# A change to a kernel

A Trainium2 kernel in raw Bass. Each change is traced through the code before it is run; then its result is given, and at the end why.

## The inputs

From the reference program:

~~~python
D_MODEL = 1024
BATCH = 1
SEQ = 256
DEPTH = 1
HEAD_DIM = 64
N_Q_HEADS = D_MODEL // HEAD_DIM
N_KV_HEADS = N_Q_HEADS // 4
Q_PER_KV = N_Q_HEADS // N_KV_HEADS
ATTN_WIDTH = N_Q_HEADS * HEAD_DIM
KV_WIDTH = N_KV_HEADS * HEAD_DIM
WINDOW = 128
ATTN_BLOCK = 128
ROPE_THETA = 10000.0
CONV_WIDTH = D_MODEL
CONV_KERNEL = 3
N_BRANCH = 2
IN_WIDTH = ATTN_WIDTH + 2 * KV_WIDTH + 3 * CONV_WIDTH + N_BRANCH * D_MODEL
N_EXPERTS = 32
TOP_K = 4
D_FF = D_MODEL
SWIGLU_LIMIT = 7.0
SWIGLU_ALPHA = 1.702
MOE_BLOCK = 128
RMS_EPS = 1e-5
kernel_name = "hybrid_swa_shortconv_moe_block"
_drawn_inputs = setup_inputs
def setup_inputs(seed: int = 0) -> dict:
    key = jax.random.key(seed)
    ks = jax.random.split(key, 20)
    f32 = jnp.float32
    nrm = lambda k, shape, s: jax.random.normal(k, shape, f32) * s
    L = DEPTH
    return {
        "x": nrm(ks[0], (BATCH, SEQ, D_MODEL), 1.0),
        "g_mix": 1.0 + nrm(ks[1], (L, D_MODEL), 0.02),
        "w_in": nrm(ks[2], (L, D_MODEL, IN_WIDTH), D_MODEL ** -0.5),
        "b_in": nrm(ks[3], (L, IN_WIDTH), 0.02),
        "sinks": nrm(ks[4], (L, N_Q_HEADS), 0.5),
        "w_conv": nrm(ks[5], (L, CONV_KERNEL, CONV_WIDTH), CONV_KERNEL ** -0.5),
        "w_attn_o": nrm(ks[6], (L, ATTN_WIDTH, D_MODEL), ATTN_WIDTH ** -0.5),
        "w_conv_o": nrm(ks[7], (L, CONV_WIDTH, D_MODEL), CONV_WIDTH ** -0.5),
        "w_out": nrm(ks[8], (L, D_MODEL, D_MODEL), D_MODEL ** -0.5),
        "g_ffn": 1.0 + nrm(ks[9], (L, D_MODEL), 0.02),
        "w_router": nrm(ks[10], (L, D_MODEL, N_EXPERTS), D_MODEL ** -0.5),
        "b_router": nrm(ks[11], (L, N_EXPERTS), 0.01),
        "w_gate": nrm(ks[12], (L, N_EXPERTS, D_MODEL, D_FF), D_MODEL ** -0.5),
        "b_gate": nrm(ks[13], (L, N_EXPERTS, D_FF), 0.02),
        "w_up": nrm(ks[14], (L, N_EXPERTS, D_MODEL, D_FF), D_MODEL ** -0.5),
        "b_up": nrm(ks[15], (L, N_EXPERTS, D_FF), 0.02),
        "w_down": nrm(ks[16], (L, N_EXPERTS, D_FF, D_MODEL), D_FF ** -0.5),
        "b_down": nrm(ks[17], (L, N_EXPERTS, D_MODEL), 0.02),
        "g_final": 1.0 + nrm(ks[18], (D_MODEL,), 0.02),
    }
def setup_inputs(seed=0):
    import zlib
    import numpy as np
    out = dict(_drawn_inputs(seed))
    spreads = {}
    factors = {'sinks': 4.911, 'b_gate': 6.776, 'b_up': 8.0, 'b_down': 6.53, 'g_final': 2.902}
    for name, (base, spread) in spreads.items():
        noise = np.random.default_rng([zlib.crc32(name.encode()), seed]).standard_normal(out[name].shape)
        drawn = base * np.exp(spread * noise) if base else spread * noise
        out[name] = __import__('jax').numpy.asarray(drawn.astype(out[name].dtype))
    for name, factor in factors.items():
        out[name] = (out[name] * factor).astype(out[name].dtype)
    return out
~~~

## The kernel

This version passes the check below. Parts that the changes do not touch are left out, as marked.

~~~python
from contextlib import ExitStack
import concourse.bass as bass
import numpy as np
from concourse import mybir
F32 = mybir.dt.float32
F32R = mybir.dt.float32r
BF16 = mybir.dt.bfloat16
I32 = mybir.dt.int32
U32 = mybir.dt.uint32
ALU = mybir.AluOpType
ACT = mybir.ActivationFunctionType
AX = mybir.AxisListType
P = 128
D = 1024
KB = D // P
T = 256
TT = T // P
HD = 64
NQ = D // HD
NKV = NQ // 4
NE = 32
TOPK = 4
EPS = 1e-5
LIMIT, ALPHA = 7.0, 1.702
CW = 64
CAP = 64
NJ = T * TOPK // CAP - 1
NK = T // CAP - 1
NEVER = 999.0
MASKED = -3.0e38
PW = 256
BQ = D // 4
NIN = 6 * NKV + 2
NP1 = NIN + 12
RING1 = 3
RUN = 4
RUNS = KB // RUN
RING = 40 // RUN
AREAS = RUN // 2
PHYS = [5, 2, 9, 3, 4, 1, 0, 6, 7, 8]
EARLY = 5
EP = 3 * RUNS
UNROLL = 5
FREED = (0, 1, 4)
LAST = NE * EP - 1
HALVED = (EP, *(RING + p for p in FREED), LAST - 3, LAST - 2, LAST - 1, LAST)
SSQ0 = 2 + 2 * NKV
RSTD0 = 4
WARM, KEEP_WARM = 3, 1
FIRST_ROWS, FIRST_TURNED = (6, 5), (1, 3)
PAIRS = ((4, 5), (0, 1), (2, 3))
Q_BANKS, C_BANKS = (2, 3), (0, 6)
X_BANKS, B_BANKS, GA_BANKS, GC_BANKS = (1, 2), (0, 6), (1, 2), (0, 7)
assert EP * UNROLL % RING == 0 and NE % UNROLL == 2
C_ID, C_COL, C_FIRST = 0, 128, 136
C_TRI, C_ONE = 136, 264
C_IOTA, C_UP = 392, 456
C_SPENT = 520
C_SEL, C_M0, C_M1 = 520, 552, 680
C_COS, C_SIN = 936, 1192
C_W = C_SPENT + D
def shape_constants():
    c = np.zeros((P, C_W), np.float32)
    p = np.arange(P)
    c[:, C_ID:C_ID + P] = np.eye(P)
    c[:, C_TRI:C_TRI + P] = p[:, None] < p[None, :]
    c[:, C_ONE:C_ONE + P] = 1.0
    c[:, C_M0:C_M0 + P] = np.where(p[None, :] <= p[:, None], 0.0, MASKED)
    dist = p[:, None] + P - np.arange(2 * P)[None, :]
    c[:, C_M1:C_M1 + 2 * P] = np.where((dist >= 0) & (dist < P), 0.0, MASKED)
    c[:, C_IOTA:C_IOTA + CW] = np.where(np.arange(CW) < CAP, np.arange(CW) - NEVER, -5 * T - NEVER)
    half = HD // 2
    inv = np.float32(10000.0) ** (-np.arange(half, dtype=np.float32) / np.float32(half))
    ang = np.arange(T, dtype=np.float32)[None, :] * inv[p % half][:, None]
    c[:, C_COS:C_COS + T] = np.cos(ang)
    c[:, C_SIN:C_SIN + T] = np.sin(ang) * np.where(p % HD < half, -1.0, 1.0)[:, None]
    c[:, C_COL] = p
    c[:, C_UP:C_UP + CW] = np.arange(CW)
    c[:, C_COL + 1] = -0.5
    c[:, C_SEL:C_SEL + NE] = p[:, None] % NE == np.arange(NE)[None, :]
    return c
class Steps:
    def __init__(self, eng, sem):
        self.eng, self.sem, self.n, self.base = eng, sem, 0, 0
    def link(self, ins):
        ins.then_inc(self.sem, 1)
        self.n += 1
        self.eng.wait_ge(self.sem, self.base + self.n)
    def begin_loop(self, i, per_turn):
        self.at, self.per_turn, self.before = self.n, per_turn, self.base
        self.base = self.before + i * per_turn
    def end_loop(self, turns):
        assert self.n - self.at == self.per_turn, (self.n - self.at, self.per_turn)
        self.base = self.before
        self.n = self.at + self.per_turn * turns
def hybrid_block(nc, A, out):
    ctx = ExitStack()
    with ctx:
        def sb(name, shape, dt=F32):
            return ctx.enter_context(nc.sbuf_tensor(name, shape, dt))
        def sem(name):
            return ctx.enter_context(nc.semaphore(name))
# ... lines 103 to 128 left out
        psum = ctx.enter_context(nc.psum_tensor("psum", [P, 8, 512], F32))
        def slot(s):
            return ring[:, s // AREAS, (s % AREAS) * KB * PW:(s % AREAS + 1) * KB * PW]
        def parts(name, at, shape):
            return nc.alloc_sbuf_tensor_at(name, shape, F32R, offset=at)
        def at_slot(s):
            return ring_at + s * KB * PW * 4
# ... lines 136 to 142 left out
        w2 = parts("w2", at_slot(12), [P, 2, 2, 2, KB, P])
        wH, wL = w2[:, :, 0], w2[:, :, 1]
# ... lines 145 to 152 left out
        V = ph1[:, 512:1024].rearrange("p (a c) -> p a c", a=TT)
# ... lines 154 to 165 left out
        S = work[:, 256:512]
# ... lines 167 to 218 left out
        blocks_done = sem("blocks_done")
        low_taken = sem("low_taken")
        q_low, cc_low = sem("q_low"), sem("cc_low")
        wH_ready, first_high = sem("wH_ready"), sem("first_high")
        wL0_ready, wL1_ready = sem("wL0_ready"), sem("wL1_ready")
# ... lines 224 to 235 left out
        x1_turned, xT_ready, logits_ready = sem("x1_turned"), sem("xT_ready"), sem("logits_ready")
        x1_first, x1_first_turned, xT_first = sem("x1_first"), sem("x1_first_turned"), sem("xT_first")
        logits_first = sem("logits_first")
        Gr_ready, rows_ready, xe_turned = sem("Gr_ready"), sem("rows_ready"), sem("xe_turned")
        first_hot, half_gathered = sem("first_hot"), sem("half_gathered")
        rows_half, first_turned = sem("rows_half"), sem("first_turned")
        shifted_ready, topexp_ready, M_ready, ranks_ready = (sem("shifted_ready"), sem("topexp_ready"),
                                                             sem("M_ready"), sem("ranks_ready"))
        nov_ready, wgt_ready, wT_turned, wT_ready = (sem("nov_ready"), sem("wgt_ready"), sem("wT_turned"),
                                                     sem("wT_ready"))
        Gw_ready, gathered, xe_ready, xe_half = sem("Gw_ready"), sem("gathered"), sem("xe_ready"), sem("xe_half")
        gmin_ready, sig_ready, act_ready = sem("gmin_ready"), sem("sig_ready"), sem("act_ready")
        act_turned, aT_ready, S_turned, S_ready, ysb_ready, scattered = (
            sem("act_turned"), sem("aT_ready"), sem("S_turned"), sem("S_ready"), sem("ysb_ready"), sem("scattered"))
        ov_pe, ov_dve = sem("ov_pe"), sem("ov_dve")
        bdn_in = sem("bdn_in")
        gfin_in, x2g_ready, out_done = sem("gfin_in"), sem("x2g_ready"), sem("out_done")
        out_ready = [[sem(f"out_ready{t}{h}") for h in range(2)] for t in range(TT)]
        def pieces(w):
            return w.rearrange("(k p) n -> p k n", p=P)
        w_in, w_ao, w_co, w_o = (pieces(A[n][0]) for n in ("w_in", "w_attn_o", "w_conv_o", "w_out"))
        experts = [A[n].rearrange("l e (p h r) n -> (l e) p h r n", p=P, r=RUN) for n in ("w_gate", "w_up")]
        experts.append(A["w_down"].rearrange("l e (h p r) n -> (l e) p h r n", p=P, r=RUN))
        KCOL, VCOL = D // PW, D // PW + 1
        first = (D + 512) // PW
        CB, CC, CX, GA, GC = (first + 4 * n for n in range(5))
        body_cols = [0, CC, CX, CB, GA, GC]
        def phys(r):
            return PHYS[r]
        def out_bank(i, t):
            n = NIN + 2 * NKV + i
            return n % 3 if t == 0 else {0: 5, NKV - 1: (n + 1) % 3}.get(i, n % 3)
        def first_weights(half):
            ks = slice(4 * half, 4 * half + 4)
            return (wH[:, 0, :, ks, :].rearrange("p m k n -> p k m n"),
                    slot(0).rearrange("p (k m n) -> p k m n", k=KB, m=2)[:, ks])
        def turned(k):
            return psum[:, 0, 0:T] if k == 0 else psum[:, 3 + k // 2, (k % 2) * T:(k % 2 + 1) * T]
        block = ctx.enter_context(nc.Block())
        @block.sync
        def _(sp):
            def load1(s, src):
                sp.dma_start(slot(s).rearrange("p (k n) -> p k n", k=KB), src).then_inc(piece_full[s], 16)
            for t in range(TT):
                sp.dma_start(xres[:, t, :], A["x"][0, t * P:(t + 1) * P, :]).then_inc(x_in[t], 16)
            for half, full in enumerate((first_in, piece_full[0])):
                ks = slice(4 * half, 4 * half + 4)
                sp.dma_start(slot(0).rearrange("p (k n) -> p k n", k=KB)[:, ks],
                             w_in[:, ks, KCOL * PW:(KCOL + 1) * PW]).then_inc(full, 16)
            load1(1, w_in[:, :, VCOL * PW:(VCOL + 1) * PW])
            load1(2, w_in[:, :, 0:PW])
            sp.dma_start(cst[:, C_FIRST:C_W], A["constants"][:, C_FIRST:C_W]).then_inc(rest_in, 16)
            sp.dma_start(bv, A["b_in"][0:1, VCOL * PW:(VCOL + 1) * PW].partition_broadcast(P)).then_inc(small_in, 16)
            sp.dma_start(snk[:, :], A["sinks"][0:1, :].partition_broadcast(P)).then_inc(small_in, 16)
            sp.dma_start(wr[:, :, :], A["w_router"][0].rearrange("(k p) e -> p k e", p=P)).then_inc(small_in, 16)
            sp.dma_start(brt[:, :], A["b_router"][0:1, :].partition_broadcast(P)).then_inc(small_in, 16)
            sp.dma_start(g2k[:, :], A["g_ffn"][0].rearrange("(p k) -> p k", k=KB)).then_inc(small_in, 16)
            def load_run(e, p, r):
                s = phys(p % RING)
                src = experts[r // RUNS][bass.ds(e, 1), :, r % RUNS, :, :]
                sp.dma_start(ring[:, s, :], src.rearrange("a p r n -> p (a r n)")).then_inc(slot_full[s], 16)
            def load_halves(e, p, r, wait):
                s = phys(p % RING)
                src = experts[r // RUNS][e:e + 1, :, r % RUNS, :, :]
                first = half_full[HALVED.index(p)]
                cuts = ((0, 2, first), (2, 4, slot_full[s]))
                if p == LAST:
                    cuts = ((0, 2, first), (2, 3, quarter_full), (3, 4, slot_full[s]))
                if p == RING:
                    cuts = ((0, 1, first), (1, 2, first), (2, 4, slot_full[s]))
                for h, (a, b, full) in enumerate(cuts):
                    wait(h)
                    sp.dma_start(ring[:, s, a * D:b * D], src[:, :, a:b, :].rearrange("a p r n -> p (a r n)")).then_inc(full, 16)
            def slot_split(n):
                sp.wait_ge(wL0_ready, n + (1 - RING1))
                sp.wait_ge(wL1_ready, n + (1 - RING1))
            ahead = [(0, 1), (0, 2), (0, 3), (0, 4), (0, 5), (1, 0)]
            with sp.Fori(0, NKV - 1) as i:
# ... lines 314 to 316 left out
            def place_bias(part):
                if part < 2:
                    sp.wait_ge(bias_cut, part + 1)
                else:
                    sp.wait_ge(bias_rest, 2)
                for quarter in range(4):
                    sp.dma_start(bias3[(2 - part) * NE:(3 - part) * NE, :, quarter * BQ:(quarter + 1) * BQ],
                                 bcut[quarter:P:4, part, :, :]).then_inc(bias_out, 16)
# ... lines 325 to 328 left out
            for nth, src in enumerate(tail):
                if n == NP1 - 2:
                    sp.wait_ge(blocks_done, 2 * (NIN + 2 * NKV - 1))
                    load_run(0, 3, 3)
                if n == NP1 - 1:
                    sp.wait_ge(blocks_done, 2 * (NIN + 2 * NKV))
                    load_run(0, 4, 4)
                if nth == 1:
# ... lines 337 to 351 left out
                if n == NIN + 5:
                    sp.wait_ge(blocks_done, 2 * NIN)
                    load_run(0, 1, 1)
                    sp.wait_ge(o_ready, NKV)
                    sp.wait_ge(zL_ready, NKV)
                    load_run(0, 2, 2)
            def load_expert(e, c, wait):
                for r in range(EP):
                    if isinstance(e, int) and e * EP + r in HALVED:
                        load_halves(e, e * EP + r, r, lambda h: wait(r, h))
                    elif wait(r, phys((c * EP + r) % RING)):
                        load_run(e, c * EP + r, r)
            def expert_turn(it, first):
                for c in range(UNROLL):
                    def wait(r, s):
# ... lines 367 to 380 left out
                        else:
                            for area in range(s * AREAS, (s + 1) * AREAS):
                                if area < RING1:
                                    slot_split(max(n for n in range(NP1) if n % RING1 == area) + RING1)
                                elif area == RING1:
                                    sp.wait_ge(blocks_done, 2 * NIN)
                                else:
                                    sp.wait_ge(blocks_done, 2 * (NP1 - 1 if area < 14 else NP1))
                        return True
                    load_expert(it * UNROLL + c, c, wait)
# ... lines 391 to 416 left out
        def _(pe):
            def bank(b, lo=0, n=512):
                return psum[:, b, lo:lo + n]
            def project_T(b, n, par, src, between=None):
                high, low = src
                for m in range(2):
# ... lines 423 to 425 left out
                    for k in range(KB):
                        for x in (low, high):
                            pe.matmul(bank(b, m * T, T), wH[:, par, m, k, :], x[:, k, :], start=(k == 0 and x is low),
                                      stop=False)
                    pe.wait_ge((wL0_ready, wL1_ready)[m], n + 1)
                    for k in range(KB):
                        mm = pe.matmul(bank(b, m * T, T), wL[:, par, m, k, :], high[:, k, :], start=False, stop=(k == KB - 1))
                    mm.then_inc(blocks_done, 1)
            def project_both(b, n, par, both, between=None):
                for m in range(2):
                    if m and between is not None:
                        between()
                    pe.wait_ge(wH_ready, n * 2 + (m + 1))
                    for k in range(KB):
                        pe.matmul(bank(b[m]).rearrange("p (x t) -> p x t", x=2), wH[:, par, m, k, :], both[:, :, k, :],
                                  start=(k == 0), stop=(k == KB - 1))
                    pe.wait_ge((wL0_ready, wL1_ready)[m], n + 1)
                    for k in range(KB):
                        mm = pe.matmul(bank(b[m], 0, T), wL[:, par, m, k, :], both[:, 0, k, :], start=False, stop=(k == KB - 1),
                                       skip_group_check=True)
                    mm.then_inc(blocks_done, 1)
            def project(b, n, par, src, between=None, late=None, by_rows=None):
                high, low = src
                pe.wait_ge(wH_ready, n * 2 + 2)
                def block(t, ks, within=None):
                    for k, x, w in [(k, x, wH) for k in ks for x in (low, high)] + [(k, high, wL) for k in ks]:
                        if w is wL and k == ks[0]:
                            if t == 0:
                                pe.wait_ge(wL0_ready, n + 1)
                                pe.wait_ge(wL1_ready, n + 1)
                            if within is not None:
                                within()
                        mm = pe.matmul(bank(b[t], t * PW, PW).rearrange("p (m n) -> p m n", m=2),
                                       x[:, k, t * P:(t + 1) * P], w[:, par, :, k, :],
                                       start=(k == 0 and x is low), stop=(k == KB - 1 and w is wL))
                    return mm
                if by_rows is not None:
                    block(0, range(KB)).then_inc(blocks_done, 1)
                    between()
                    block(1, range(KB), by_rows).then_inc(blocks_done, 1)
                    return
                if late is not None:
                    for t in range(TT):
                        block(t, range(KB - 2))
                    late()
                for t in range(TT):
                    if t and between is not None:
                        between()
                    mm = block(t, range(KB) if late is None else range(KB - 2, KB))
                mm.then_inc(blocks_done, 2)
            def turn_normed(done):
                for t in range(TT):
                    for k in range(KB):
                        if k % 2 == 0:
                            pe.wait_ge(normed_ready, 4 * t + k // 2 + 1)
                        tr = pe.transpose(turned(k)[:, t * P:(t + 1) * P], normed[:, t, k * P:(k + 1) * P], ident)
                        if t == TT - 1 and (k == 0 or k % 2):
                            tr.then_inc(done, 1)
            def project_first(banks, src):
                high, low = src
                for k in range(KB):
                    pe.wait_ge(hT_ready, k + 1)
                    if k % 4 == 0:
                        pe.wait_ge(first_high, k // 4 + 1)
                    for m in range(2):
                        for x in (low, high):
                            pe.matmul(bank(banks[m], 0, T), wH[:, 0, m, k, :], x[:, k, :], start=(k == 0 and x is low), stop=False)
                for m in range(2):
                    pe.wait_ge((wL0_ready, wL1_ready)[m], 1)
                    for k in range(KB):
                        mm = pe.matmul(bank(banks[m], 0, T), wL[:, 0, m, k, :], high[:, k, :], start=False, stop=(k == KB - 1))
                    mm.then_inc(blocks_done, 1)
            pe.wait_ge(kz_ready, 1)
            for n in range(WARM):
# ... lines 500 to 512 left out
            with pe.Fori(0, NKV) as i:
# ... lines 514 to 516 left out
                def scores():
# ... lines 518 to 524 left out
                    for m in range(2):
                        for h in range(2):
                            a = slice(64 * h, 64 * h + 64)
                            mm = pe.matmul(bank(4 + h, m * T, T), q[a, m, P:2 * P], kcur[a, :], start=True,
                                           stop=True, tile_position=(64 * h, 0))
                    mm.then_inc(scores_ready, 1)
                def scores_and_raw():
                    scores()
                    pe.wait_ge(raw_ready, i + 2)
# ... lines 534 to 553 left out
                for kb in range(2):
                    for h in range(2):
                        mm = pe.matmul(o[64 * h:64 * h + 64, :, 1, :], vcur[:, kb, :],
                                       pT[:, 4 + 4 * h + kb:4 + 4 * h + kb + 3:2, :], start=(kb == 0), stop=(kb == 1),
                                       tile_position=(0, 64 * h))
                mm.then_inc(o_ready, 1)
                pe.wait_ge(sums_ready, i * 2 + 2)
            n = NIN
            for i in range(NKV):
                for src in (zz, aa):
                    if n >= NIN + 3:
                        pe.wait_ge(branch_read, n - NIN - 2)
                    if i == 0 and src is zz:
                        pe.wait_ge(zL_ready, NKV)
# ... lines 568 to 574 left out
            def turn_rows(i, t):
                for k in range(2):
                    at = i * PW + k * P
                    tr = pe.transpose(bank(3 + i % 3, k * T + t * P, P), xres[:, t, at:at + P], ident)
                return tr
            def turn_x1(i):
                pe.wait_ge(x1_ready, i + 1)
                for t in range(TT):
                    tr = turn_rows(i, t)
                tr.then_inc(x1_turned, 1)
            def route_rows(i, t):
                for k in range(2 * i, 2 * i + 2):
                    mm = pe.matmul(bank(7 - t, 0, NE), xT[:, k, t * P:(t + 1) * P], wr[:, k, :],
                                   start=(k == 0), stop=(k == KB - 1))
                return mm
            def route(i):
                pe.wait_ge(xT_ready, i + 1)
                for t in range(TT):
                    route_rows(i, t)
            def last_rows_first():
                pe.wait_ge(x1_first, 1)
                pe.wait_ge(xT_ready, 1)
                turn_rows(NKV - 1, 0).then_inc(x1_first_turned, 1)
                pe.wait_ge(xT_ready, NKV - 1)
                route_rows(NKV - 2, 0)
            pe.wait_ge(merged_ready, NKV - 1)
            for i in range(NKV):
                if i == 3:
                    pe.wait_ge(x1_ready, 1)
                project((out_bank(i, 0), out_bank(i, 1)), n, n % 2, (mH, mL), None if i == 0 else lambda: turn_x1(i - 1),
                        (lambda: pe.wait_ge(merged_ready, NKV)) if i == 0 else None,
                        last_rows_first if i == NKV - 1 else None)
                n += 1
# ... lines 608 to 616 left out
            def residual(t, h):
                pe.matmul(bank(2 * t + h), ident, xres[:, t, h * 512:(h + 1) * 512], start=True, stop=False,
                          skip_group_check=True)
# ... lines 620 to 625 left out
            pe.matmul(bank(7, 128, NE), one16, Mb[:, 0, :], start=True, stop=False)
            pe.matmul(bank(7, 128, NE), one16, Mb[:, 1, :], start=False, stop=True).then_inc(ranks_ready, 1)
            def gather(nth):
                pe.wait_ge(Gr_ready, nth + 1)
                for t in range(TT):
                    x_runs = xres[:, t, :].rearrange("p (i h r) -> p i h r", h=RUNS, r=RUN)
                    for h in range(RUNS):
                        mm = pe.matmul(psum[64 * h:64 * h + 64, 6, :].rearrange("p (i r) -> p i r", r=RUN), Gr[:, t, :],
                                       x_runs[:, :, h, :], start=(t == 0), stop=(t == TT - 1), tile_position=(0, 64 * h))
                mm.then_inc(gathered, 1)
            def turn_xe(nth):
                pe.wait_ge(rows_ready, nth + 1)
                for r in range(RUN):
                    tr = pe.transpose(bank(6, r * P, P), rows.rearrange("p (i r) -> p i r", r=RUN)[:, :, r], ident)
                tr.then_inc(xe_turned, 1)
            def gather_first(half):
                for t in range(TT):
                    if half == 0:
                        pe.wait_ge((first_hot, Gr_ready)[t], 1)
                    x_runs = xres[:, t, :].rearrange("p (i h r) -> p i h r", h=RUNS, r=RUN)
                    for h in range(RUNS):
                        mm = pe.matmul(psum[64 * h:64 * h + 64, FIRST_ROWS[half], 0:256].rearrange("p (i r) -> p i r", r=2), Gr[:, t, :],
                                       x_runs[:, :, h, 2 * half:2 * half + 2], start=(t == 0), stop=(t == TT - 1),
                                       tile_position=(0, 64 * h))
                mm.then_inc((half_gathered, gathered)[half], 1)
            def turn_first(half):
                pe.wait_ge((rows_half, rows_ready)[half], 1)
                for r in range(2 * half, 2 * half + 2):
                    tr = pe.transpose(bank(FIRST_TURNED[half], r * P, P), rows.rearrange("p (i r) -> p i r", r=RUN)[:, :, r], ident)
                tr.then_inc((first_turned, xe_turned)[half], 1)
            def add_bias(b, bias_of):
                for h in range(2):
                    pe.matmul(psum[64 * h:64 * h + 64, b, :], chosen[:, :], bias3[:, bias_of, h * 512:(h + 1) * 512],
                              start=True, stop=False, tile_position=(0, 64 * h))
            def wide(b, src, first_p, uses, bias_of, base=None, between=None):
                if bias_of is not None and not (base == 0 and first_p == 0):
                    add_bias(b, bias_of)
# ... lines 663 to 690 left out
            def scatter(nth, chunk):
                pe.wait_ge(ysb_ready, chunk)
                pe.wait_ge(S_ready, chunk)
                for t in range(TT):
                    for h in range(2):
                        pe.matmul(bank(2 * t + h), S[64 * h:64 * h + 64, t * P:(t + 1) * P],
                                  ysb[64 * h:64 * h + 64, :], start=False, stop=False, skip_group_check=True,
                                  tile_position=(64 * h, 0)).then_inc(scattered, 1)
            def turn_weights(j):
                pe.wait_ge(Gw_ready, j + 1)
                for t in range(TT):
                    tr = pe.transpose(bank(4, t * P, P), Gw[:, t, :, :].rearrange("p h c -> p (h c)"), ident)
                tr.then_inc(S_turned, 1)
            def turn_act(j):
                pe.wait_ge(act_ready, j + 1)
                for b in range(4):
                    tr = pe.transpose(bank(5, b * P, P), act_runs[:, b // RUN, :, b % RUN], ident)
                tr.then_inc(act_turned, 1)
            def turn_wgt():
                pe.wait_ge(wgt_ready, 1)
                for t in range(TT):
                    tr = pe.transpose(bank(6, t * P, P)[0:NE], wgt[:, t, 0:NE], ident)
                tr.then_inc(wT_turned, 1)
            def spread_down_bias():
                pe.wait_ge(bdn_in, 16)
                for t in range(TT):
                    for h in range(2):
                        pe.matmul(bank(2 * t + h), wT[:, t * P:(t + 1) * P], bdn[:, h * 512:(h + 1) * 512], start=False,
                                  stop=False, skip_group_check=True).then_inc(scattered, 1)
            def at(j, n):
                return isinstance(j, int) and j == n
# ... lines 722 to 760 left out
            def uses_in(it):
                return lambda p: it * (16 * UNROLL * EP // RING) + 16 * (p // RING + 1)
            def group(it):
                for c in range(UNROLL):
                    expert(it * UNROLL + c, c, uses_in(it))
# ... lines 766 to 783 left out
                def turn_last():
                    turn_act(b)
                    turn_weights(b)
# ... lines 787 to 816 left out
                    def uses(p):
                        return j * 16 + 16 * ((NE * EP - 1 - p) // RING + 2)
# ... lines 819 to 836 left out
            def split_high(n, s, uses, par, fresh=False, rise=1):
                act_e.wait_ge(piece_full[s], uses)
                for m in range(2):
                    if not fresh:
                        act_e.wait_ge(blocks_done, n * 2 + (m - 3))
                    nc.scalar.copy(wH[:, par, m, :, :],
                                   slot(s).rearrange("p (k n) -> p k n", k=KB)[:, :, m * P:(m + 1) * P],
                                   ).then_inc(wH_ready, rise if m == 0 else 1)
            def split_high_in_turn(i, c):
                split_high(i * 6 + (2 + c), (2 + c) % RING1, i * 32 + 16 * ((2 + c) // RING1 + 1), c % 2)
            def take_low(i, nth, banks, col, to):
                for b in range(2):
                    act_e.wait_ge(blocks_done, i * 12 + (9 + 2 * nth + b))
                    nc.scalar.activation(to[b], psum[:, banks[b], T:2 * T], ACT.Identity,
                                         bias=bT[:, bass.ds(i * 2 + (2 * col + b), 1)]).then_inc(part_low, 1)
            def gate_rows(which, i):
                return [which[:, bass.ds(i * 2 + b, 1), :].rearrange("p a t -> p (a t)") for b in range(2)]
            def open_gate(i, nth, which):
                act_e.wait_ge(sums_ready, i * 2 + nth + 1)
                gate = which.rearrange("p (i m) t -> p i (m t)", m=2)[:, bass.ds(i, 1), :]
                nc.scalar.activation(gate, gate, ACT.Sigmoid).then_inc(gates_ready, 1)
# ... lines 858 to 926 left out
            def sum_high(i):
                act_e.wait_ge(msum_ready, i + 1)
                nc.scalar.copy(mH[:, 2 * i:2 * i + 2, :], raw).then_inc(mH_ready, 1)
# ... lines 930 to 951 left out
            def take_rows(nth):
                act_e.wait_ge(gathered, nth + 1)
                nc.scalar.copy(rows, psum[:, 6, :]).then_inc(rows_ready, 1)
            def split_piece(n):
                split_high(n, n % RING1, 16 * (n // RING1 + 1), n % 2)
            def turn_piece(i):
                act_e.wait_ge(x1_turned, i + 1)
                nc.scalar.copy(xT[:, 2 * i:2 * i + 2, :].rearrange("p k t -> p (k t)"),
                               psum[:, 3 + i % 3, :]).then_inc(xT_ready, 1)
# ... lines 961 to 977 left out
            def take_act(j, to=aT):
                act_e.wait_ge(act_turned, j + 1)
                nc.scalar.copy(to.rearrange("p (h b) c -> p b h c", h=2),
                               psum[:, 5, :].rearrange("p (b h c) -> p b h c", b=4, h=2)).then_inc(aT_ready, 1)
            def take_y(used):
                act_e.wait_ge(weights_used, used)
                nc.scalar.copy(ysb, psum[:, 7, :]).then_inc(ysb_ready, 1)
            def squash(j):
                act_e.wait_ge(gmin_ready, j + 1)
                nc.scalar.activation(sg, gm, ACT.Sigmoid, scale=ALPHA).then_inc(sig_ready, 1)
# ... lines 988 to 1035 left out
        def _(dve):
            v = nc.vector
            steps = Steps(dve, dve_step)
            def rotate(dst):
                for quarter in range(4):
                    a, b = 32 * quarter, 32 * (quarter ^ 1)
                    ins = v.tensor_copy(swp[a:a + 32, :, :], raw[b:b + 32, :, :])
                steps.link(ins)
                cos = cst[:, C_COS:C_COS + T].unsqueeze(1).broadcast_to([P, 2, T])
                sin = cst[:, C_SIN:C_SIN + T].unsqueeze(1).broadcast_to([P, 2, T])
                v.tensor_tensor(dst, raw, cos, ALU.mult)
                steps.link(v.tensor_tensor(swp, swp, sin, ALU.mult))
                v.tensor_tensor(dst, dst, swp, ALU.add).then_inc(rotated, 1)
            def split_low(n, par):
                dve.wait_ge(first_high, 2)
                v.tensor_tensor(wL[:, par, 1, :, :], slot(n).rearrange("p (k n) -> p k n", k=KB)[:, :, P:2 * P],
                                wH[:, par, 1, :, :].bitcast(F32), ALU.subtract).then_inc(wL1_ready, 1)
            def split_both(n, s, par):
                for m, done in enumerate((wL0_ready, wL1_ready)):
                    dve.wait_ge(wH_ready, n * 2 + (m + 1))
                    v.tensor_tensor(wL[:, par, m, :, :], slot(s).rearrange("p (k n) -> p k n", k=KB)[:, :, m * P:(m + 1) * P],
                                    wH[:, par, m, :, :].bitcast(F32), ALU.subtract).then_inc(done, 1)
            def split_low_in_turn(i, c):
                split_both(i * 6 + (2 + c), (2 + c) % RING1, c % 2)
# ... lines 1060 to 1064 left out
            def mean_rows_in(t):
                dve.wait_ge(ssq_ready, t + 1)
                v.tensor_scalar(small[:, 2 + t:3 + t], small[:, t:t + 1], 1.0 / D, EPS, ALU.mult, ALU.add).then_inc(ms_ready, 1)
            mean_rows_in(0)
            for t in range(TT):
# ... lines 1070 to 1079 left out
            for k in range(KB):
                if k == 2:
                    dve.wait_ge(first_high, 1)
                    dve.wait_ge(piece_full[0], 16)
                    v.tensor_copy(*first_weights(1)).then_inc(first_high, 1)
                dve.wait_ge(hH_ready, k + 1 if k < 2 else 2 * (k // 2) + 2)
                v.scalar_tensor_tensor(hL[:, k, :], turned(k), g1T[:, k:k + 1],
                                       hH[:, k, :].bitcast(F32), ALU.mult, ALU.subtract).then_inc(hT_ready, 1)
            dve.wait_ge(par_turned, 2)
            v.tensor_copy(parT[:, 8:92], psum[:, 2, 0:84]).then_inc(par_ready, 1)
            split_low(0, 0)
            dve.wait_ge(wL0_ready, 1)
            for n in (1, 2):
                split_both(n, n, n % 2)
            dve.wait_ge(raw_ready, 1)
            dve.wait_ge(rest_in, 16)
            rotate(kT)
            dve.wait_ge(blocks_done, 4)
            dve.wait_ge(small_in, 16 * 5)
            v.tensor_tensor(V, psum[:, 6, :].rearrange("p (t c) -> p t c", t=TT), bv.unsqueeze(1).broadcast_to([P, TT, PW]),
                            ALU.add).then_inc(bank6_read, 1)
            for h in range(2):
                ins = v.tensor_copy(sinks.rearrange("p (i h m) -> p i h m", h=2, m=2)[:, :, h, :],
# ... lines 1103 to 1107 left out
            with dve.Fori(0, NKV) as i:
                steps.begin_loop(i, 12)
                split_low_in_turn(i, 1)
                dve.wait_ge(q_low, i * 2 + 2)
                v.tensor_tensor(raw, psum[:, Q_BANKS[0]:Q_BANKS[1] + 1, 0:T], raw, ALU.add).then_inc(raw_ready, 1)
                dve.wait_ge(raw_ready, i + 2)
                rotate(q)
# ... lines 1115 to 1136 left out
                v.tensor_scalar(small[:, 16:24], small[:, 8:16], -1.0, None, ALU.mult).then_inc(max_ready, 1)
                dve.wait_ge(blocks_done, i * 12 + 10)
                dve.wait_ge(cc_ready, i + 1)
                dve.wait_ge(part_low, i * 8 + 2)
# ... lines 1141 to 1156 left out
                v.tensor_tensor(s1, s1, small[:, 44:48].unsqueeze(2).broadcast_to([P, 4, T]), ALU.mult).then_inc(p_ready, 1)
                dve.wait_ge(blocks_done, i * 12 + 12)
                dve.wait_ge(part_low, i * 8 + 4)
                for b in range(2):
# ... lines 1161 to 1163 left out
                split_low_in_turn(i, 5)
                dve.wait_ge(blocks_done, i * 12 + 14)
                dve.wait_ge(part_low, i * 8 + 6)
                gate = ga[:, bass.ds(i * 2, 2), :]
                v.tensor_tensor(gate, psum[:, GA_BANKS[0]:GA_BANKS[1] + 1, 0:T], gate, ALU.add).then_inc(sums_ready, 1)
                split_low_in_turn(i, 6)
                dve.wait_ge(blocks_done, i * 12 + 16)
                dve.wait_ge(part_low, i * 8 + 8)
                for b in range(2):
# ... lines 1173 to 1185 left out
            for i in range(NKV):
# ... lines 1187 to 1195 left out
                for gate, tmp in ((gc, raw), (ga, swp)):
                    split_both(n + 1, (n + 1) % RING1, (n + 1) % 2)
                    dve.wait_ge(blocks_done, 2 * (n + 1))
                    a, b = PAIRS[n % 3]
                    if n < NIN + 2 * NKV - 1:
                        dve.wait_ge(low_taken, 2 * (n - NIN + 1))
                        steps.link(v.tensor_tensor(tmp, psum[:, a:b + 1, 0:T], tmp, ALU.add))
                    summed = flat(tmp) if n < NIN + 2 * NKV - 1 else psum[:, a, :]
                    v.tensor_tensor(flat(tmp), summed, flat(gate[:, 2 * i:2 * i + 2, :]), ALU.mult).then_inc(branch_read, 1)
                    n += 1
                dve.wait_ge(branch_read, 2 * (i + 1))
                v.tensor_tensor(raw, raw, swp, ALU.add).then_inc(msum_ready, 1)
                dve.wait_ge(mH_ready, i + 1)
                v.tensor_tensor(mL[:, 2 * i:2 * i + 2, :], raw, mH[:, 2 * i:2 * i + 2, :].bitcast(F32),
                                ALU.subtract).then_inc(merged_ready, 1)
            dve.wait_ge(merged_ready, NKV)
            sums = small[:, 12:20].rearrange("p (t i) -> p t i", t=TT)
            split_both(n + 1, (n + 1) % RING1, (n + 1) % 2)
            last_xT = psum[:, 3, :].rearrange("p (k t) -> p k t", k=2)
            def mean_rows(t):
                dve.wait_ge(ssq_ready, SSQ0 - 1 + t)
                v.scalar_tensor_tensor(small[:, 8 + t:9 + t], sums[:, t, NKV - 1:NKV], 1.0 / D, small[:, 6 + t:7 + t], ALU.mult,
                                       ALU.add).then_inc(ms_ready, 1)
            def largest(t):
                dve.wait_ge(rstd_ready, 3 + t)
                dve.wait_ge((logits_first, logits_ready)[t], 1)
                steps.link(v.scalar_tensor_tensor(lg[:, t, :], psum[:, 7 - t, 0:NE], small[:, 10 + t:11 + t], brt[:, :], ALU.mult,
                                                  ALU.add))
                steps.link(v.max(top8[:, t, :], lg[:, t, :]))
            def without_four(t):
                steps.link(v.memset(top8[:, t, TOPK:8], MASKED))
                return v.match_replace(less4[:, t, :], top8[:, t, :], guarded[:, t, :], MASKED)
            for i in range(NKV):
                last = i == NKV - 1
                for t in range(TT):
                    if last:
                        dve.wait_ge(blocks_done, 2 * n + t + 1)
                    else:
                        dve.wait_ge(blocks_done, 2 * (n + 1))
                    xs = xres[:, t, i * PW:(i + 1) * PW]
                    ins = v.tensor_tensor(xs, psum[:, out_bank(i, t), t * PW:(t + 1) * PW], xs, ALU.add)
                    if last and t == 0:
                        ins.then_inc(x1_first, 1)
                        dve.wait_ge(x1_first_turned, 1)
                        v.tensor_copy(xT[:, 6:8, 0:P], last_xT[:, :, 0:P]).then_inc(xT_first, 1)
                        mean_rows(0)
                ins.then_inc(x1_ready, 1)
                n += 1
                if n + 1 < NP1:
                    split_both(n + 1, (n + 1) % RING1, (n + 1) % 2)
                if i == NKV - 2:
                    dve.wait_ge(ssq_ready, 2 + 2 * (NKV - 1))
                    steps.link(v.tensor_reduce(small[:, 6:8], sums[:, :, 0:NKV - 1], AX.X, ALU.add))
                    steps.link(v.tensor_scalar(small[:, 6:8], small[:, 6:8], 1.0 / D, EPS, ALU.mult, ALU.add))
            largest(0)
            dve.wait_ge(x1_turned, NKV)
            v.tensor_copy(xT[:, 6:8, P:T], last_xT[:, :, P:T]).then_inc(xT_ready, 1)
            mean_rows(1)
            without_four(0)
            largest(1)
            steps.link(without_four(1))
            v.tensor_tensor(Mb[:, :, :], less4[:, :, TOPK:TOPK + NE], lg, ALU.not_equal).then_inc(M_ready, 1)
            v.tensor_tensor(below, lg, top8[:, :, 0:1].broadcast_to([P, TT, NE]), ALU.subtract).then_inc(shifted_ready, 1)
            dve.wait_ge(M_ready, 1)
            steps.link(v.tensor_tensor(Mr0, Mb[:, :, 0:1].rearrange("p t e -> p (t e)"), small[:, 10:12], ALU.mult))
            dve.wait_ge(ranks_ready, 1)
            for t in range(TT):
                v.tensor_scalar(Gr[:, t, :], count_up, psum[:, 7, 64 + t * NE:65 + t * NE], Mr0[:, t:t + 1], ALU.is_equal,
                                ALU.mult).then_inc((first_hot, Gr_ready)[t], 1)
            steps.link(v.scalar_tensor_tensor(pos[:, :, 0:NE], psum[:, 7, 64:128].rearrange("p (t e) -> p t e", t=TT),
                                              -NEVER, Mb[:, :, :], ALU.add, ALU.mult))
            def one_hot(nth, table, at):
                dve.wait_ge(gathered, nth)
                for t in range(TT):
                    ins = v.tensor_scalar(Gr[:, t, :], iota, table[:, t, at], small[:, 10 + t:11 + t], ALU.is_equal, ALU.mult)
                ins.then_inc(Gr_ready, 1)
# ... lines 1272 to 1278 left out
            def one_hot_weights(j, table, weights, at):
                for t in range(TT):
                    ins = v.tensor_scalar(Gw[:, t, :, :], iota.unsqueeze(1).broadcast_to([P, 2, CW]), table[:, t, at],
                                          weights[:, t, at], ALU.is_equal, ALU.mult)
                ins.then_inc(Gw_ready, 1)
            def swiglu(j, used):
                dve.wait_ge(weights_used, used + RUNS)
                v.tensor_scalar(gm, psum[:, 4, :], LIMIT, None, ALU.min).then_inc(gmin_ready, 1)
                dve.wait_ge(gmin_ready, j + 1)
                dve.wait_ge(sig_ready, j + 1)
                steps.link(v.tensor_tensor(gm, gm, sg, ALU.mult))
                dve.wait_ge(weights_used, used + 2 * RUNS)
                steps.link(v.tensor_scalar(uc, psum[:, 5, :], LIMIT, -LIMIT, ALU.min, ALU.max))
                v.scalar_tensor_tensor(act, uc, 1.0, gm, ALU.add, ALU.mult).then_inc(act_ready, 1)
            def take_weights(j):
                dve.wait_ge(S_turned, j + 1)
                v.tensor_copy(S, psum[:, 4, 0:256]).then_inc(S_ready, 1)
            def gained(hs):
                return (xe.rearrange("p (h r) c -> p h r c", h=RUNS)[:, hs],
                        psum[:, 6, :].rearrange("p (r h c) -> p h r c", r=RUN, h=RUNS)[:, hs],
                        g2k.rearrange("p (h r) -> p h r", h=RUNS)[:, hs])
            def take_xe(nth):
                dve.wait_ge(xe_turned, nth + 1)
                for h in range(RUNS):
                    to, turned, gain = gained(h)
                    ins = v.tensor_tensor(to, turned, gain.unsqueeze(2).broadcast_to([P, RUN, CW]), ALU.mult)
                ins.then_inc(xe_ready, 1)
# ... lines 1306 to 1339 left out
            with dve.If(nov > 0):
# ... lines 1341 to 1344 left out
                steps.link(ins)
                v.tensor_reduce(ovn, ovF, AX.X, ALU.add).then_inc(ov_dve, 1)
                dve.wait_ge(ov_pe, 2)
                v.tensor_copy(ovo, psum[0:NE, 6, 300:301])
# ... lines 1349 to 1371 left out
            def times_gain(b):
                dve.wait_ge(ssq_ready, SSQ0 + b + 1)
                t, at = b // 2, slice((b % 2) * 512, (b % 2 + 1) * 512)
                v.tensor_tensor(normed[:, t, at], psum[:, b, :], gbc[:, at], ALU.mult).then_inc(x2g_ready, 1)
            def mean_square(t):
                dve.wait_ge(ssq_ready, SSQ0 + 2 * t + 2)
                v.tensor_scalar(small[:, 48 + t:49 + t], small[:, 44 + 2 * t:45 + 2 * t], small[:, 45 + 2 * t:46 + 2 * t], EPS,
                                ALU.add, ALU.add).then_inc(ms_ready, 1)
            times_gain(0)
            mean_square(0)
# ... lines 1382 to 1388 left out
        def _(pool):
# ... lines 1390 to 1392 left out
            for t in range(TT):
                pool.wait_ge(ms_ready, t + 1)
                g.tensor_tensor(small[:, 4 + t:5 + t], small[:, 2 + t:3 + t], cst[:, C_COL + 1:C_COL + 2],
                                ALU.pow).then_inc(rstd_ready, 1)
            def split_low(n, s, par):
                pool.wait_ge(first_high, 2)
                g.tensor_tensor(wL[:, par, 0, :, :], slot(s).rearrange("p (k n) -> p k n", k=KB)[:, :, 0:P],
                                wH[:, par, 0, :, :].bitcast(F32), ALU.subtract).then_inc(wL0_ready, 1)
            split_low(0, 0, 0)
            pool.wait_ge(kz_ready, 5)
# ... lines 1403 to 1419 left out
            def choose(e, nth):
                if nth is not None:
                    pool.wait_ge(act_turned, nth)
                g.tensor_copy(chosen[:, :], pick[:, bass.ds(e, 1)].broadcast_to([3 * NE, CW])).then_inc(picked, 1)
# ... lines 1424 to 1438 left out
_INS = ["x", "g_mix", "w_in", "b_in", "sinks", "w_conv", "w_attn_o", "w_conv_o", "w_out", "g_ffn", "w_router", "b_router",
        "w_gate", "b_gate", "w_up", "b_up", "w_down", "b_down", "g_final"]
def kernel(**inputs):
# ... lines 1442 to 1447 left out
    for name, a in given.items():
        arrays[f"in_{name}"] = a
        args[name] = nc.dram_tensor(f"in_{name}", a.shape, mybir.dt.from_np(a.dtype), kind="ExternalInput").ap()
    out = nc.dram_tensor("out_0", (1, T, D), F32, kind="ExternalOutput").ap()
# ... lines 1452 to 1455 left out
~~~

## The check

Each version is built for the chip and then run in the instruction-level simulator with its race detector on. The run must end, and the outputs must be finite and agree with the reference within bounds. A version can fail by a data race, a semaphore race, a deadlock, NaN or inf, wrong values, a read of memory that it has not written, or a refusal by the build. The simulator fills memory that was never written with NaN and refuses most reads of bytes that still belong to an earlier tile.

## Change 1, to the kernel above

~~~diff
--- before.py
+++ after.py
@@ -47,6 +47,7 @@
 SSQ0 = 2 + 2 * NKV
 RSTD0 = 4
 WARM, KEEP_WARM = 3, 1
+OUT_BANKS = ((1, 5), (0, 2), (1, 5), (0, 2))
 FIRST_ROWS, FIRST_TURNED = (6, 5), (1, 3)
 PAIRS = ((4, 5), (0, 1), (2, 3))
 Q_BANKS, C_BANKS = (2, 3), (0, 6)
@@ -263,8 +264,7 @@
         def phys(r):
             return PHYS[r]
         def out_bank(i, t):
-            n = NIN + 2 * NKV + i
-            return n % 3 if t == 0 else {0: 5, NKV - 1: (n + 1) % 3}.get(i, n % 3)
+            return OUT_BANKS[i][t]
         def first_weights(half):
             ks = slice(4 * half, 4 * half + 4)
             return (wH[:, 0, :, ks, :].rearrange("p m k n -> p k m n"),
@@ -459,6 +459,27 @@
                                        x[:, k, t * P:(t + 1) * P], w[:, par, :, k, :],
                                        start=(k == 0 and x is low), stop=(k == KB - 1 and w is wL))
                     return mm
+                def wide_block(t, ks):
+                    for k in ks:
+                        pe.matmul(bank(b[t]).rearrange("p (x m n) -> p x m n", x=2, m=2), high[:, k, t * P:(t + 1) * P],
+                                  w2[:, par, :, :, k, :], start=(k == 0), stop=(k == KB - 1))
+                    for k in ks:
+                        mm = pe.matmul(bank(b[t], 0, PW).rearrange("p (m n) -> p m n", m=2), low[:, k, t * P:(t + 1) * P],
+                                       wH[:, par, :, k, :], start=False, stop=(k == KB - 1), skip_group_check=True)
+                    return mm
+                if by_rows is None and n > 1:
+                    pe.wait_ge(wL0_ready, n + 1)
+                    pe.wait_ge(wL1_ready, n + 1)
+                    if late is not None:
+                        for t in range(TT):
+                            wide_block(t, range(KB - 2))
+                        late()
+                    for t in range(TT):
+                        if t and between is not None:
+                            between()
+                        mm = wide_block(t, range(KB) if late is None else range(KB - 2, KB))
+                        mm.then_inc(blocks_done, 1)
+                    return
                 if by_rows is not None:
                     block(0, range(KB)).then_inc(blocks_done, 1)
                     between()
@@ -1233,7 +1254,11 @@
                     else:
                         dve.wait_ge(blocks_done, 2 * (n + 1))
                     xs = xres[:, t, i * PW:(i + 1) * PW]
-                    ins = v.tensor_tensor(xs, psum[:, out_bank(i, t), t * PW:(t + 1) * PW], xs, ALU.add)
+                    if last:
+                        ins = v.tensor_tensor(xs, psum[:, out_bank(i, t), t * PW:(t + 1) * PW], xs, ALU.add)
+                    else:
+                        steps.link(v.tensor_tensor(xs, psum[:, out_bank(i, t), PW:2 * PW], xs, ALU.add))
+                        ins = v.tensor_tensor(xs, psum[:, out_bank(i, t), 0:PW], xs, ALU.add)
                     if last and t == 0:
                         ins.then_inc(x1_first, 1)
                         dve.wait_ge(x1_first_turned, 1)
~~~

### Trace

1. Hunks in order.
 - `OUT_BANKS` is added.
 - `out_bank(i, t)` now gives (1,5), (0,2), (1,5), (0,2). It gave (1,5), (2,2), (0,0), (1,2).
 - `project` gains `wide_block`, which uses w2, wH, bank b[t], wL0_ready, wL1_ready and blocks_done. It is taken when `by_rows is None and n > 1`.
 - The DVE residual add for i = 0..2 becomes two adds, of columns 256..511 and 0..255, with a dve_step link between them.

2. Which blocks take the new path? The output projections start at n = 26 + 8 = 34. Blocks 34, 35 and 36 pass `by_rows=None`, and 37 passes `last_rows_first`. So 34..36 are wide and 37 keeps `block`. The printed reader agrees: `last` reads `t * PW`, the others read both halves.

3. Arithmetic and shapes. `w2` is [P, 2, 2, 2, KB, P] and `wH, wL = w2[:, :, 0], w2[:, :, 1]`. Hence `w2[:, par, :, :, k, :]` is [128, 2, 2, 128], 512 moving columns. Columns 0..255 receive high*wH and 256..511 receive high*wL. The second loop adds low*wH into 0..255. The three products match the old list. Output is 512 fp32, exactly one 2 KiB bank, which is the matmul limit.

4. Accumulation bits. The start at k=0 clears the bank and writes all 512 columns. For block 34 the split run does k 0..5 for banks 1 and 5, then k 6..7 with start false. The two rows use different banks, so neither start clears the other. By the Trainium skill's PSUM page, a later matmul without the first flag adds where the bit is set, so the half-bank low products accumulate. The sum is right.

5. wL waits. They now stand before everything, at n+1 = 35 for block 34. DVE runs `split_both(n + 1)` at n = 33 before the last merge, giving piece 34. Piece 35 is split before the output adds, 36 after the first add, and 37 after the second. Block 35 needs only piece 35 before `turn_x1(0)`; block 36 needs piece 36, split after x1_ready reaches 1 and before DVE waits for block 35. No cycle appears.

6. Banks. Block 34 writes 1 and 5, last used by branch blocks 31 and 30 under PAIRS; `merged_ready, NKV - 1` covers both. Block 35 writes 0 and 2; block 32's bank 2 is covered by `merged_ready, NKV` in `late`. Block 36 reuses 1 and 5 after `turn_x1(0)` waited x1_ready 1. Block 37 reuses 0 and 2 after `turn_x1(1)` waited x1_ready 2. `turn_x1(2)` writes bank 3+2 = 5 only after x1_ready 3, so block 36's reads of bank 5 have finished.

7. DVE adds. The first updates xs, `steps.link` waits for it, then the second reads xs. That closes the same-engine read-after-write. Each add has one PSUM input. x1_ready hangs on the second add of t=1.

8. blocks_done counts. The old path ended with `mm.then_inc(blocks_done, 2)` after both rows. The new one puts `mm.then_inc(blocks_done, 1)` inside the t loop. Totals are unchanged: 70, 72, 74. The intermediate values 69, 71 and 73 are new, published while t=1 is still to run. Who waits on an odd value?
 - DVE waits 2(n+1) for 34..36, and 75 for block 37's first row: fine.
 - SP waits 66, 68, 74 and 76 in the printed lines: even.
 - ACT in `split_high`: `act_e.wait_ge(blocks_done, n * 2 + (m - 3))`, then a copy into `wH[:, par, m, :, :]`.

9. Is the odd ACT wait enough? For piece 36, par 0, m=0, the wait is 72 - 3 = 69. Before the change the semaphore jumped from 68 to 70, so 69 meant both rows of block 34 were done. Now 69 is reached after row block t=0 of block 34. Row block t=1 then still reads `w2[:, 0, :, :, k, :]` and `wH[:, 0, :, k, :]` for k = 6, 7, both m halves. ACT may overwrite `wH[:, 0, 0, :, :]` at that moment. In `project_T` the increment follows a completed m half, which is what the ACT wait was written for; here the increment follows a t half that uses both m.

10. Repeat for piece 37: par 1, m=0 waits 71. Block 35 gives 71 after t=0, then runs `turn_x1(0)` and the whole t=1 block, k = 0..7, reading `wH[:, 1, 0]`. The window is 16 matmuls wide, plus the wait for x1_ready. Here the overwrite could also precede the reads and spoil values.

11. Does another edge close it? Input for piece 36 goes to slot 0, gated by splitting of piece 33, and piece 37 by piece 34, so piece_full comes early. DVE's wL writes follow its own waits of 70 and 72, so they are ordered. The ACT call order around `split_piece` is left out; only an ACT wait on x1_ready or a later blocks_done placed before each split would order it. `turn_piece(0)` waits x1_turned 1, incremented before block 35's t=1, so that one would not protect piece 37. No printed line supplies such an order.

12. Weighing: maths, banks, legality and totals close. The open fault is ACT's copy into wH at 69 or 71 against PE reads of t=1. It is an unordered write and read of SBUF, met first at block 34 or 35, and the race detector should report it before any output comparison. The residual doubt is the unseen ACT order. The forecast is a data race.

Verdict before the run: it fails with a data race (chance of passing: 9 in 100).

### Result

The version failed with a data race.

~~~text
RaceCondition: Single-core race (core 0)
WRITE(w2_54) without proper synchronization with prior op READ(w2_54) which is PE instruction #1291, but this WRITE is only synchronized with PE instructions through #1290.
Prior Instruction I-1397 :  PE Matmult out=[dt.float32@psum_set+2560:[[4096, 128], [1, 512]]] in=[dt.float32r@w2_54_set+768:[[8192, 128], [1024, 4], [1, 128]], dt.float32r@mH_55_set+1664:[[2048, 128], [1, 128]]] start_tensor_calc=False stop_tensor_calc=False tile_size=(128, 128) tile_position=(0, 0) 
Current Instruction I-3226 : ACT TensorCopy wait:S[blocks_done]>=69 out=[dt.float32r@w2_54_set:[[8192, 128], [1, 1024]]] in=[dt.float32@ring_set:[[40960, 128], [256, 8], [1, 128]]]  update:S[wH_ready]++1
~~~

## Trying a fix

Steps 8 and 9 found it. READ #1291 at `w2_54_set+768` is k = 6; `mH_55_set+1664` is 6 * 256 + 128, so t = 1, into bank 5 (2560 / 512), in block 34. ACT's copy for piece 36 has `blocks_done>=69`, published after row t = 0.

~~~diff
--- before.py
+++ after.py
@@ -479,5 +479,5 @@
                             between()
                         mm = wide_block(t, range(KB) if late is None else range(KB - 2, KB))
-                        mm.then_inc(blocks_done, 1)
+                    mm.then_inc(blocks_done, 2)
                     return
                 if by_rows is not None:
~~~

The count again jumps 68 to 70 to 72 to 74 on the last matmul of row t = 1, so ACT's waits for 69 and 71 cover every read of both m halves, for pieces 36 and 37. Totals stay, and DVE's even waits and block 37's 75 are untouched. `turn_x1` never needs the odd values, so no cycle arises. Left-out bank users after block 37 are the remaining risk; block 37 now uses bank 0, whose read precedes `x1_first`. A pass is likely. Chance of passing: 88 in 100.

The patched version passed the check.

The run confirms that one increment of 2 after both rows removes the race; it was not run on a chip. This cures the fault: both rows read both `m` halves, so no earlier release of either half would be sound. The patch gives up the count after row t=0 in blocks 34 to 36, on which no printed wait needs to rely. The same line mends piece 37's wait for 71, which the failing run did not reach. Bank choice, wide products and two-part add stay, untested one by one.

## Why change 1 failed

Where a wait on a count is all that orders a write behind the reads of the same bytes, the value waited for may be reached only when all those reads are behind it; this follows from the message and the code. Before the change, `mm.then_inc(blocks_done, 2)` after both rows of blocks 34 to 36 gave ACT's odd waits that meaning. A chip could be harmed too: the Trainium skill's architecture overview calls unsynchronised concurrent access to the same memory a real hazard. Which values would be spoilt is not run.

The trace in hindsight. The forecast was right, and steps 8 to 10 decided it. Step 8's list of SP waits leaves out the printed `2 * NIN`, 52, which is also even. Step 11 left the unseen ACT call order open; the message settles it for piece 36. Its word "only" is too narrow: an ACT wait for `x1_turned` 1 before piece 36's copy, or 2 before piece 37's, would also order it, since PE runs `turn_x1(0)` after block 34 and `turn_x1(1)` after block 35. Piece 37's wait of 71 is the same fault one block later and was not run separately. The patched version has neither, since its counts go 68, 70, 72, 74 through these blocks.

To carry over. When one increment of 2 at the end of a block is split into increments inside a loop, list every wait that lands on the new odd value, and check that all reads of the buffer it releases come before that increment, or that another wait orders the write after them.
